# A change to a kernel

A Trainium2 kernel in raw Bass. Each change is traced through the code before it is run; then its result is given, and at the end why.

## The inputs

From the reference program:

~~~python
D_MODEL = 2048
BATCH = 1
SEQ = 256
DEPTH = 1
GRID_W = 64
CTX_LEN = 256
EPS = 1e-6
N_MOD = 6
D_MIX = D_MODEL
D_FOURIER = D_MIX // 2
N_FOURIER_GROUPS = 4
FOURIER_GROUP = D_FOURIER // N_FOURIER_GROUPS
D_SSM = D_MIX - D_FOURIER
SSM_HEAD_DIM = 64
SSM_HEADS = D_SSM // SSM_HEAD_DIM
SSM_GROUPS = 2
SSM_STATE = 128
SSM_CONV = 3
SSM_CHUNK = 128
D_BC = SSM_GROUPS * SSM_STATE
D_XBC = D_SSM + 2 * D_BC
OFF_Z = D_FOURIER
OFF_XBC = OFF_Z + D_SSM
OFF_DT = OFF_XBC + D_XBC
D_IN_PROJ = OFF_DT + 2 * SSM_HEADS
PEER_HEADS = 8
PEER_TOPK = 16
PEER_N_KEYS = 128
PEER_EXPERTS = PEER_N_KEYS * PEER_N_KEYS
PEER_KEY_DIM = 128
PEER_HALF = PEER_KEY_DIM // 2
PEER_TOKEN_BLOCK = 128
kernel_name = 'fourier_ssd_peer_hybrid_dit'
~~~

The reference program's inputs, by name, type and shape:

~~~text
x: float32 [1, 256, 2048]
c: float32 [1, 2048]
ctx: float32 [1, 256, 2048]
c_ctx: float32 [2048]
w_mod: float32 [1, 2048, 12288]
b_mod: float32 [1, 12288]
g_pre_mix: float32 [1, 2048]
g_post_mix: float32 [1, 2048]
g_pre_ffn: float32 [1, 2048]
g_post_ffn: float32 [1, 2048]
w_in: float32 [1, 2048, 3616]
w_fmix: float32 [1, 4, 256, 256]
conv_w: float32 [1, 3, 1536]
conv_b: float32 [1, 1536]
dt_bias_f: float32 [1, 16]
dt_bias_b: float32 [1, 16]
a_log_f: float32 [1, 16]
a_log_b: float32 [1, 16]
d_skip_f: float32 [1, 16]
d_skip_b: float32 [1, 16]
ssm_norm_w: float32 [1, 1024]
w_out: float32 [1, 2048, 2048]
w_query: float32 [1, 2048, 1024]
sub_keys_1: float32 [1, 8, 128, 64]
sub_keys_2: float32 [1, 8, 128, 64]
expert_u: float32 [1, 16384, 2048]
expert_v: float32 [1, 16384, 2048]
~~~

## The kernel

This version passes the check below. Parts that the changes do not touch are left out, as marked.

~~~python
from contextlib import ExitStack
import concourse.bass as bass
from concourse import mybir
F32 = mybir.dt.float32
U32 = mybir.dt.uint32
ALU = mybir.AluOpType
ACT = mybir.ActivationFunctionType
AX = mybir.AxisListType
P = 128
D = 2048
KT = D // P
NQ = 512
EPS = 1e-6
HEADS, HD = 16, 64
OFF_XBC, OFF_DT = 2048, 3584
XBLK, BBLK, NBLK = 8, 10, 12
GROUPS = 4
NF = 129
PH = 8
TOPK = 16
NKEYS = 128
UNITS = 2 * PH
GR = 4
NU = 8
EARLY = 5
# ... lines 26 to 44 stand in the diff
C_C, C_CTX, C_BMOD, C_GPM, C_GQM, C_GPF, C_GQF, C_CW, C_CB, C_NW = 0, 16, 32, 128, 144, 160, 176, 192, 228, 240
NCOL = 248
K_ID, K_ONE, K_TU, K_TL, K_MF, K_MB = range(6)
NCST = 6
KIB = 256
RING = ([("in", OFF_XBC + n * NQ) for n in range(3)]
# ... lines 51 to 59 left out
PIECES = 4
# ... lines 61 to 63 left out
LATE = 5
# ... lines 65 to 71 left out
KEYS_AFTER, PAIRS_AFTER = 1, 5
FIRST_KEYS_AFTER, FIRST_PAIRS_AFTER, FIRST_WEIGHTS_AFTER = 4, 9, 3
WEIGHTS_AFTER = 15
# ... lines 75 to 86 stand in the diff
        PS = ctx.enter_context(nc.psum_tensor("PS", [P, 8, NQ], F32))
        def sem(name):
            return ctx.enter_context(nc.semaphore(name))
        def at(kib, words):
            assert int(kib * KIB) + words <= 207 * KIB
            return arena[:, int(kib * KIB):int(kib * KIB) + words]
# ... lines 93 to 96 left out
        xrow = [at(64 + 8 * t, D) for t in range(2)]
# ... lines 98 to 117 left out
        BT = at(156, 1024).rearrange("p (g t) -> p g t", g=2)
# ... lines 119 to 124 left out
        Grow = [at(96, D), at(104, D), at(170, D), at(80, D)]
        h2T = [at(80 + 8 * t, D).rearrange("p (k t) -> p k t", k=KT) for t in range(2)]
        keys = at(152, 2048).rearrange("p (h n) -> p h n", h=PH)
        qT = at(162, 2048).rearrange("p (h t) -> p h t", h=PH)
# ... lines 129 to 143 stand in the diff
        misc = at(187.5, 896)
        temp = at(191, 16 * KIB)
        modrow = [temp[:, 512 * i:512 * i + 512] for i in range(2)]
# ... lines 147 to 154 left out
        rows_dram = nc.dram_tensor("tail_rows", (64, P), F32, kind="Internal").ap()
        cum_dram = nc.dram_tensor("cum_rows", (P, P), F32, kind="Internal").ap()
# ... lines 157 to 160 left out
        used = [0]
        def small(n, space=misc, dtype=F32):
            a = used[0]
            used[0] += n
            assert used[0] <= 896
            return space.bitcast(dtype)[:, a:a + n] if dtype != F32 else space[:, a:a + n]
        cols = small(NCOL)
# ... lines 168 to 171 left out
        ssq, rstd = small(4), small(4)
        gsq, grs = small(4), small(4)
        ysq, yss = small(8), small(2)
        xsq, fsq, fss = small(2), small(8), small(2)
        warm = small(1)
# ... lines 177 to 184 stand in the diff
        exu = exv.bitcast(U32)
# ... lines 186 to 194 stand in the diff
        def per_head(v, d, t):
            return dth(v)[:, d, t, :].unsqueeze(2).to_broadcast([P, HEADS, HD])
# ... lines 197 to 231 left out
        dram_out, grow_in = sem("dram_out"), sem("grow_in")
        x1_ready, h2_ready = [sem(n) for n in (
            "x1_ready", "h2_ready")]
# ... lines 235 to 244 stand in the diff
        nmax_ready, eexp_ready, idx_ready, gate_ready = sem("nmax_ready"), sem("eexp_ready"), sem("idx_ready"), sem("gate_ready")
        u_used, v_used, coef_ready = sem("u_used"), sem("v_used"), sem("coef_ready")
        gelu_ready, coef_done, route_step = [sem(n) for n in (
            "gelu_ready", "coef_done", "route_step")]
        tailc_ready, dtpart_ready = sem("tailc_ready"), sem("dtpart_ready")
        fsq_ready, out_ready, out_done = [sem(n) for n in (
            "fsq_ready", "out_ready", "out_done")]
        block = ctx.enter_context(nc.Block())
        def chain(eng, order):
            count = [0]
            def step(ins):
                count[0] += 1
                ins.then_inc(order, 1)
                eng.wait_ge(order, count[0])
# ... lines 259 to 261 left out
        def _(sp):
            wide = {"in": w_in, "out": w_out, "query": w_query}
            def ring_load(j):
# ... lines 265 to 275 left out
                name, c0 = RING[j]
                src = wide[name].rearrange("(k p) n -> p k n", p=P)[:, :, c0:c0 + NQ]
                for i in range(PIECES):
                    part = slice(i * KT // PIECES, (i + 1) * KT // PIECES)
                    sp.dma_start(wring[j % 2][:, part], src[:, part]).then_inc(ring_in[j % 2], 16)
            def first_piece(i):
                part = slice(i * KT // PIECES, (i + 1) * KT // PIECES)
                src = w_in.rearrange("(k p) n -> p k n", p=P)[:, part, OFF_XBC:OFF_XBC + NQ]
                sp.dma_start(wring[R_XBC][:, part], src).then_inc(piece_in[i], 16)
            def chunk_load(c):
# ... lines 286 to 290 left out
                c0 = D + c * NQ if c < 4 else (c - 4) * NQ
# ... lines 292 to 311 left out
            def decay_load(i):
                c, d = divmod(i, 2)
                r0 = 64 * d + HEADS * c
                src = cum_dram[r0:r0 + HEADS, :].rearrange("h l -> (h l)").unsqueeze(0).to_broadcast([P, HEADS * P])
# ... lines 316 to 320 left out
            def grow_load(v):
                src = rows_dram[KT * v:KT * v + KT, :].rearrange("k p -> (k p)").unsqueeze(0).to_broadcast([P, D])
# ... lines 323 to 339 left out
            sp.dma_start(dft, dft_in).then_inc(late_in, 16)
# ... lines 341 to 348 left out
            for t in range(2):
                sp.dma_start(xrow[t], x[t * P:(t + 1) * P, :]).then_inc(row_in[t], 16)
# ... lines 351 to 355 left out
            sp.wait_ge(keys_zero, 1)
            sp.dma_start(keys[0:64, :, 0:NKEYS], k1t).then_inc(keys_in, 16)
# ... lines 358 to 387 stand in the diff
            for i in range(2):
                for s in range(2):
# ... lines 390 to 392 left out
            def tail_load(s, half, k, slots=tail_slot):
                src = w_mod[k * P:(k + 1) * P, half * 1024 + 4096:half * 1024 + 5120]
                nc.gpsimd.dma_start(slots[s], src).then_inc(tail_in[s], 16)
# ... lines 396 to 447 left out
                pool.wait_ge(tail_used, 6 * KT if n < LATE else 6 * KT + n - LATE + 1)
                tail_load(n % LATE, 6 + n // KT, n % KT, tail_late)
# ... lines 450 to 458 stand in the diff
                if n < U_EARLY:
                    if n == EARLY - 1:
                        pool.wait_ge(h2_ready, 2)
                    if n >= EARLY:
                        pool.wait_ge(u_used, n - EARLY + 1)
                    gather(expert_u, early[n % EARLY], early_in[n % EARLY], n)
                    return
                if n == U_EARLY:
                    pool.wait_ge(q_ps, UNITS)
                if n >= U_EARLY + NU:
                    pool.wait_ge(u_used, n - NU + 1)
# ... lines 470 to 508 stand in the diff
            A = nc.scalar.activation
            act.wait_ge(small_in, 16 * N_SMALL)
            A(s2[:, :, 0], cols[:, C_C:C_C + KT], ACT.Silu).then_inc(s2_ready, 1)
            A(s2[:, :, 1], cols[:, C_CTX:C_CTX + KT], ACT.Silu).then_inc(s2_ready, 1)
            for t in range(4):
# ... lines 514 to 516 left out
                A(square_out, (xrow + ctxrow)[t], ACT.Square, accum_out=ssq[:, t:t + 1]).then_inc(ssq_ready, 1)
                act.wait_ge(var_ready, t + 1)
                A(rstd[:, t:t + 1], rstd[:, t:t + 1], ACT.Sqrt).then_inc(std_ready, 1)
            def hT_out(t):
                for q in range(4):
                    act.wait_ge(xt_ps, 4 * t + q + 1)
                    A(hT[:, t // 2, 4 * q:4 * q + 4, (t % 2) * P:(t % 2 + 1) * P],
                      PS[:, 4 + q, :].rearrange("p (k t) -> p k t", k=4), ACT.Copy).then_inc(ht_evac, 1)
# ... lines 525 to 690 left out
            def softmax_exp(u):
                p = u % 2
                act.wait_ge(nmax_ready, u + 1)
                A(eexp[p], tops[p], ACT.Exp, bias=nmax[:, p:p + 1], accum_out=esum[:, p:p + 1]).then_inc(eexp_ready, 1)
            h2T_out(0)
            for u in range(UNITS):
                t, h = divmod(u, PH)
                act.wait_ge(q_ps, u + 1)
                A(qT[:, h, t * P:(t + 1) * P], PS[:, 4 + u % 2, 0:P], ACT.Copy).then_inc(q_evac, 1)
# ... lines 700 to 707 left out
            scores_out(UNITS - 1)
            softmax_exp(1)
            def slots_out(blk):
# ... lines 711 to 721 stand in the diff
                    act.wait_ge(g_ps, b - 1)
                o = oh2[b % 2]
                for i in range(BATCH):
                    ins = A(o[:, i, :], iota128, ACT.Abs, bias=eT[:, 1, b * BATCH + i:b * BATCH + i + 1])
                step(ins)
# ... lines 727 to 729 left out
                ins.then_inc(oh2_ready, 1)
            def g_out(b):
                blk, t = divmod(b * BATCH, P)
                act.wait_ge(g_ps, b + 1)
                A(G[blk][:, :, t:t + BATCH], PS[:, 6 + b % 2, :].rearrange("p (t i) -> p i t", t=BATCH), ACT.Copy).then_inc(g_evac, 1)
            def diagonal(m):
                if m >= DIAGS:
                    act.wait_ge(v_used, m - DIAGS + 1)
                A(diag_slot[m % DIAGS], ident, ACT.Copy, scale=coef[:, m:m + 1]).then_inc(coef_ready, 1)
            def unit(u):
                p = u % BUF
                for g in range(TOPK // GR):
                    act.wait_ge(u_used, u * TOPK + GR * (g + 1))
                    if g == 0:
                        act.wait_ge(gate_ready, u + 1)
                    A(gelu[:, p, GR * g:GR * g + GR], dots[:, p, GR * g:GR * g + GR], ACT.Gelu).then_inc(gelu_ready, 1)
                    act.wait_ge(gelu_ready, u * (TOPK // GR) + g + 1)
                    for j in range(GR * g, GR * g + GR):
                        n = u * TOPK + j
                        A(coef[:, n:n + 1], gelu[:, p, j:j + 1], ACT.Copy, scale=gate[:, p, j:j + 1]).then_inc(coef_done, 1)
                    act.wait_ge(coef_done, u * TOPK + GR * (g + 1))
                    if g == 0 and 1 <= u < UNITS - 1:
                        softmax_exp(u + 1)
                    first = u * TOPK + GR * g
                    for n in range(first, first + GR):
                        for m in V_AT.get(n + 6, []):
                            diagonal(m)
                    for n in range(first, first + GR):
                        if n == T_AT:
                            slots_out(0)
                            coef_out(0)
                        if n == T_MORE:
                            slots_out(1)
                        if n + 4 in G_AT:
# ... lines 764 to 770 stand in the diff
                diagonal(m)
            for b in range(BATCHES):
# ... lines 773 to 794 stand in the diff
            step = chain(dve, dve_order)
            V = nc.vector
            tt, stt, ts = V.tensor_tensor, V.scalar_tensor_tensor, V.tensor_scalar
            step(V.memset(s2pad, 0.0))
            step(V.memset(tails[:, 2 * KT:4 * KT], 0.0))
            dve.wait_ge(s2_ready, 2)
            V.tensor_copy(s2pad[:, :, 0:2], s2).then_inc(s2pad_ready, 1)
            def normalise(t):
                r = rstd[:, t:t + 1]
                dve.wait_ge(ssq_ready, t + 1)
                ts(r, ssq[:, t:t + 1], 1.0 / D, EPS, ALU.mult, ALU.add).then_inc(var_ready, 1)
# ... lines 806 to 809 left out
                ts(xn[t % 2], (xrow + ctxrow)[t], r, None, ALU.mult).then_inc(xn_ready, 1)
# ... lines 811 to 843 left out
            def tail_tiles(n0, n1):
                for n in range(n0, n1):
                    half, k = divmod(n, KT)
                    slot = n % (MORE_TAILS if half < 4 else TAILS)
                    times = n // MORE_TAILS + 1 if half < 4 else 4 * KT // MORE_TAILS + (n - 4 * KT) // TAILS + 1
                    if half >= 6:
                        slot = (n - 6 * KT) % LATE
                        times = 4 * KT // MORE_TAILS + (2 * KT // TAILS if slot < TAILS else 0) + (n - 6 * KT) // LATE + 1
                    dve.wait_ge(tail_in[slot], 16 * times)
                    acc, tile = tail_acc[half], (tail_slot if half < 4 else tail_mid if half < 6 else tail_late)[slot]
# ... lines 854 to 861 left out
            def conv(b):
# ... lines 863 to 866 left out
                src, mid = convin[b % 2], convmid[b % 2][:, 0:ns, :]
# ... lines 868 to 873 left out
            for k in range(KT):
                for s in range(2):
                    ts(hT[:, s, k, :], hT[:, s, k, :], shf[:, k, s:s + 1], None, ALU.add).then_inc(ht_shift, 1)
                if k == KT // 2 - 1:
                    dve.wait_ge(beta_ps, 2)
                    V.tensor_copy(beta, PS[:, 5, 0:P].rearrange("p (b s) -> p b s", b=AHEAD)[:, :, 0:2]).then_inc(beta_ready, 1)
            for b in range(NBLK):
                conv(b)
                if b == DT_AT + 1:
# ... lines 883 to 887 left out
                    stt(dt_abs, dt_raw, -1.0, dt_raw, ALU.mult, ALU.min).then_inc(exp_in, 1)
                    dve.wait_ge(ln_ready, 1)
                    step(stt(dt, dt_raw, 0.0, dt_abs, ALU.max, ALU.add))
                    for d in range(2):
                        ea = rowv[:, 32 + 16 * d:48 + 16 * d].unsqueeze(1).to_broadcast([P, 4, HEADS])
# ... lines 893 to 898 stand in the diff
                tail_tiles(sum(TAIL_QUOTA[:b]), sum(TAIL_QUOTA[:b + 1]))
            def h3(a):
                return a.rearrange("p (h l) -> p h l", h=HEADS)
            def d_make(i):
# ... lines 903 to 907 left out
                stt(h3(E[d]), h3(E[d]), 0.0, mask, ALU.min, ALU.add).then_inc(d_ready, 1)
            def m_make(i):
# ... lines 910 to 913 left out
                for g in range(2):
                    gt = GT[:, g, c, :].unsqueeze(1).to_broadcast([P, 8, P])
                    tt(e4[:, g], e4[:, g], gt, ALU.mult).then_inc(m_ready, 1)
# ... lines 917 to 1049 left out
            go = chain(dve, route_step)
# ... lines 1051 to 1056 left out
            def pick_keys(u):
                dve.wait_ge(sc_evac, u + 1 if u <= 1 else UNITS)
                go(V.tensor_copy(s_cur, scores[u // PH][:, u % PH, :]))
                for a in range(2):
                    top16(v12[:, a, :], i12[:, a, :], s_cur[:, a * NKEYS:(a + 1) * NKEYS], s_cut)
                go(V.tensor_copy(i12f, i12))
                c3 = cand.rearrange("p (a b) -> p a b", a=TOPK)
                go(tt(c3, v12[:, 0, :].unsqueeze(2).to_broadcast([P, TOPK, TOPK]),
                      v12[:, 1, :].unsqueeze(1).to_broadcast([P, TOPK, TOPK]), ALU.add))
            def pick_pairs(u):
                p, top = u % 2, tops[u % 2]
                top16(top, pos, cand, cand_cut)
                ts(nmax[:, p:p + 1], top[:, 0:1], -1.0, None, ALU.mult).then_inc(nmax_ready, 1)
                go(ts(posh[:, 0, :], pos, 4, None, ALU.logical_shift_right))
                go(ts(posh[:, 1, :], pos, TOPK - 1, None, ALU.bitwise_and))
                for a in range(2):
                    go(tt(onehot, posh[:, a, :].unsqueeze(2).to_broadcast([P, TOPK, TOPK]),
                          iota16.unsqueeze(1).to_broadcast([P, TOPK, TOPK]), ALU.is_equal))
# ... lines 1075 to 1081 stand in the diff
                go(V.reciprocal(esum[:, p:p + 1], esum[:, p:p + 1]))
                ts(gate[:, u % BUF, :], eexp[p], esum[:, p:p + 1], None, ALU.mult).then_inc(gate_ready, 1)
                dve.wait_ge(gate_ready, u + 1)
            def dot(n):
                u, j = divmod(n, TOPK)
# ... lines 1087 to 1092 stand in the diff
                    dve.wait_ge(u_in[s], 16 * ((n - U_EARLY) // NU + 1))
                V.tensor_tensor_reduce(out=rows, in0=rows, in1=h2row[u // PH], scale=1.0,
                                       scalar=0.0, op0=ALU.mult, op1=ALU.add,
                                       accum_out=dots[:, u % BUF, j:j + 1]).then_inc(u_used, 1)
            keys_after = {FIRST_KEYS_AFTER: 1} | {TOPK * (r - 1) + KEYS_AFTER: r for r in range(2, UNITS)}
            pairs_after = {FIRST_PAIRS_AFTER: 1} | {TOPK * (r - 1) + PAIRS_AFTER: r for r in range(2, UNITS)}
# ... lines 1099 to 1144 stand in the diff
                if n in keys_after:
                    pick_keys(keys_after[n])
                if n in pairs_after:
# ... lines 1148 to 1166 stand in the diff
            M = nc.tensor.matmul
            def ring_wait(j):
# ... lines 1169 to 1274 left out
            for b in range(AHEAD, NBLK + 2):
# ... lines 1276 to 1294 left out
                if b == DT_AT + 4:
                    pe.wait_ge(cum_ready, 1)
                    nc.tensor.transpose(PS[:, 5, 0:P], cum, ident).then_inc(cum_ps, 1)
                if b == DT_AT + 2:
# ... lines 1299 to 1304 stand in the diff
            def half_chunk(j):
                c, t = divmod(j, 2)
# ... lines 1307 to 1480 left out
            def key_scores(u):
# ... lines 1482 to 1487 left out
                M(PS[:, 6 + u % 2, 0:256], qT[:, h, t * P:(t + 1) * P], keys[:, h, :], start=True, stop=True).then_inc(sc_ps, 1)
            h2_transposes(0)
            for u in range(UNITS):
# ... lines 1491 to 1494 left out
                    key_scores(max(u - 1, 0))
                if u == H2T_AT:
# ... lines 1497 to 1537 stand in the diff
                if n == T_MORE:
                    slot_transposes(1)
                for m in V_AT[n]:
# ... lines 1541 to 1543 left out
            coef_transpose(1)
            for b in range(BATCHES):
# ... lines 1546 to 1553 stand in the diff
def _layout(i):
    import numpy as np
    f = np.float32
    n = np.arange(P)
    upper = (n[:, None] <= n[None, :])
    cst = np.stack([np.eye(P), np.ones((P, P)), upper, upper.T, np.where(upper, 0, MASKED),
# ... lines 1560 to 1563 left out
    dft = waves.reshape(2, P, 3, 256).transpose(1, 0, 2, 3).astype(f)
    conv_w = np.asarray(i["conv_w"][0]).reshape(3, NBLK, P).transpose(2, 1, 0).reshape(P, 3 * NBLK)
    cols = np.concatenate([_columns(i["c"]), _columns(i["c_ctx"]), _columns(i["b_mod"]), _columns(i["g_pre_mix"]),
                           _columns(i["g_post_mix"]), _columns(i["g_pre_ffn"]), _columns(i["g_post_ffn"]),
                           conv_w, _columns(i["conv_b"]), _columns(i["ssm_norm_w"])], axis=1)
    rows = np.concatenate([np.asarray(i[k]).reshape(-1) for k in ("dt_bias_f", "dt_bias_b", "a_log_f", "a_log_b",
# ... lines 1570 to 1580 stand in the diff
    from concourse.bass_utils import run_bass_kernel_spmd
    nc = bacc.Bacc("TRN2", target_bir_lowering=False, num_devices=1)
    arrays, args = {}, []
    for name, a in zip(NAMES, _layout(inputs)):
# ... lines 1585 to 1590 left out
~~~

## The check

Each version is built for the chip and then run in the instruction-level simulator with its race detector on. The run must end, and the outputs must be finite and agree with the reference within bounds. A version can fail by a data race, a semaphore race, a deadlock, NaN or inf, wrong values, a read of memory that it has not written, or a refusal by the build. The simulator fills memory that was never written with NaN and refuses most reads of bytes that still belong to an earlier tile.

## Change 1, to the kernel above

~~~diff
--- before.py
+++ after.py
@@ -26,19 +26,27 @@
 U_EARLY = 20
 BUF = 4
 PARTS = 4
-GC, DC = 1280, 768
+HALF = D // 2
 BLK = PH * TOPK
+DENSE = UNITS - 2
+N_DENSE = DENSE * TOPK
+SLOTS = [BLK, N_DENSE - BLK]
 BATCH = 4
 BATCHES = P // BATCH
-V_SLOTS, V_MORE = 3, 5
-TILES = 5
+V_SLOTS = 4
+TILES = 4
+LAST_TILES = 3
 DIAGS = 5
-V_SPREAD, V_PE = 88, 96
-V_AT = {n: [m for m in range(V_SPREAD) if 28 + 5 * m // 2 == n] for n in range(UNITS * TOPK)}
+V_SPREAD, V_PE = 86, 96
+V_AT = {n: [m for m in range(V_SPREAD) if 28 + 9 * m // 4 == n] for n in range(N_DENSE)}
 G_AT = {146 + 2 * b: b for b in range(BATCHES)}
-T_AT, T_MORE = 140, 238
-V_LATE = {1: [88, 89, 90], 5: [91], 9: [92], 13: [93], 17: [94], 21: [95]}
-GAIN_AT, CLOSE_AT = 200, 250
+T_AT, T_MORE = 140, 214
+V_LATE = {1: [86, 87, 88, 89], 5: [90], 9: [91], 13: [92], 17: [93], 21: [94], 25: [95]}
+ITEMS = [x for i in range(2 * TOPK) for x in (("u", N_DENSE + i), ("pair", V_PE + 2 * i))]
+ITEMS += [x for i in range(2 * TOPK) for x in (("pair", V_PE + 4 * TOPK + 2 * i), ("full", N_DENSE + i))]
+N_RING = 4
+ROWS = [m for kind, i in ITEMS for m in {"u": [], "pair": [i, i + 1], "full": [i]}[kind]]
+GAIN_AT = 200
 TAILS, MORE_TAILS = 4, 8
 MASKED = -1e30
 LOWEST = -3.0e38
@@ -75,12 +83,9 @@
 STATES = [(2, 0), (3, 0), (3, 1), (2, 1), (0, 0), (1, 1)]
 def xbc_bank(b):
     return b if b < AHEAD else 6 if b == AHEAD else b % 2
-def v_place(m):
-    if m < V_PE:
-        return m % V_SLOTS, m // V_SLOTS + 1
-    s = (m - V_PE) % V_MORE
-    return s, (V_PE // V_SLOTS if s < V_SLOTS else 0) + (m - V_PE) // V_MORE + 1
-def build(nc, x, ctx_in, w_mod, w_in, w_fmix, w_out, w_query, k1t, k2t, expert_u, expert_left, expert_right,
+def ring_count(k):
+    return 16 * U_EARLY // EARLY + sum(32 if kind == "pair" else 16 for kind, _ in ITEMS[k % N_RING:k + 1:N_RING])
+def build(nc, x, ctx_in, w_mod, w_in, w_fmix, w_out, w_query, k1t, k2t, expert_u, expert_v,
           cols_in, rows_in, cst_in, dft_in, iota_in, out):
     with ExitStack() as ctx:
         arena = ctx.enter_context(nc.sbuf_tensor("arena", [P, 207 * KIB], F32))
@@ -129,15 +134,20 @@
         scores = [at(k, 2048).rearrange("p (u n) -> p u n", u=PH) for k in (96, 170)]
         uslot = [at(8 * s, D) for s in range(NU)]
         early = [at(k, D) for k in (112, 120, 128, 191, 104)]
-        vslot = [at(k, GC) for k in (152, 157, 191, 144, 162)]
-        tile = [at(k, DC) for k in (196, 175, 149, 204, 167)]
-        acc = [at(k, GC) for k in (170, 199)]
+        vslot = [at(64 + 4 * s, HALF) for s in range(V_SLOTS)]
+        bring = [at(k, D) for k in (152, 64, 72, 199)]
+        tile = [at(k, HALF) for k in (191, 195, 172, 178)]
+        acc = [at(168, HALF), at(160, D)]
         G = [at(k, P * P).rearrange("p (i t) -> p i t", i=P) for k in (80, 0)]
-        oh1, oh2 = [[at(162 + 4 * a + 2 * b, BATCH * P).rearrange("p (t i) -> p t i", t=BATCH) for b in range(2)] for a in range(2)]
+        oh1, oh2 = [[at(160 + 4 * a + 2 * b, BATCH * P).rearrange("p (t i) -> p t i", t=BATCH) for b in range(2)] for a in range(2)]
         eT, coefT = at(180.5, 2 * P).rearrange("p (a t) -> p a t", a=2), at(181.5, P)
-        e_all = [at(k, 2 * BLK) for k in (206, 183)]
+        e_all = [at(k, 2 * BLK) for k in (168, 169)]
         coef, idx = at(185, 2 * BLK), at(186, 2 * BLK).bitcast(U32)
-        squares, squares_right, grown, grown_last = [at(k, GC) for k in (88, 116)], [at(110 + 3 * b, DC) for b in range(2)], [at(96 + 3 * b, DC) for b in range(2)], at(102, GC)
+        idx_left = at(182.75, N_DENSE).bitcast(U32)
+        x1row = [at(88 + 8 * t, D) for t in range(2)]
+        squares = [at(104 + 4 * b, HALF) for b in range(4)]
+        grown = [at(120 + 8 * b, D) for b in range(2)]
+        x1_dram = nc.dram_tensor("x1_rows", (2 * P, D), F32, kind="Internal").ap()
         dft = at(178, 1536).rearrange("p (b m n) -> p b m n", b=2, m=3)
         diag_slot = [at(178 + 0.5 * s, P) for s in range(DIAGS)]
         cst = at(184, NCST * P).rearrange("p (m n) -> p m n", m=NCST)
@@ -177,8 +187,10 @@
         nmax = small(2)
         esum = small(2)
         beta = small(2 * AHEAD).rearrange("p (b s) -> p b s", s=2)
-        fixed = small(48 + P)
-        iota16, sel32, iota128 = fixed[:, 0:16], fixed[:, 16:48], fixed[:, 48:48 + P]
+        fixed = small(48)
+        iota16, sel32 = fixed[:, 0:16], fixed[:, 16:48]
+        iota128 = small(P)
+        tops, eexp = [[small(TOPK) for _ in range(2)] for _ in range(2)]
         pairs = at(182, 3 * BUF * TOPK).rearrange("p (v b k) -> p v b k", v=3, b=BUF)
         gate, dots, gelu = [pairs[:, i] for i in range(3)]
         exv = ex[:, 1152:1408]
@@ -186,9 +198,8 @@
         v12 = exv[:, 0:32].rearrange("p (a k) -> p a k", a=2)
         i12 = exu[:, 32:64].rearrange("p (a k) -> p a k", a=2)
         i12f = exv[:, 64:96].rearrange("p (a k) -> p a k", a=2)
-        tops, pos = [exv[:, 96:112], exv[:, 224:240]], exu[:, 112:128]
+        pos = exu[:, 112:128]
         posh = exu[:, 128:160].rearrange("p (a k) -> p a k", a=2)
-        eexp = [exv[:, 192:208], exv[:, 208:224]]
         ident, ones = cst[:, K_ID, :], cst[:, K_ONE, :]
         def dth(v):
             return v.rearrange("p (d t h) -> p d t h", d=2, t=4)
@@ -235,10 +246,12 @@
         h2T_ps, h2T_evac, q_ps, q_evac, keys_zero, sc_ps, sc_evac = [sem(n) for n in (
             "h2T_ps", "h2T_evac", "q_ps", "q_evac", "keys_zero", "sc_ps", "sc_evac")]
         u_in = [sem(f"u_in{s}") for s in range(NU)]
-        v_in = [sem(f"v_in{s}") for s in range(V_MORE)]
+        v_in = [sem(f"v_in{s}") for s in range(V_SLOTS)]
+        blk_done = sem("blk_done")
+        right_added = sem("right_added")
         tile_in = [sem(f"tile_in{s}") for s in range(TILES)]
-        slots_ps, slots_evac, oh1_ready, oh2_ready, oh2c_ready = [sem(n) for n in (
-            "slots_ps", "slots_evac", "oh1_ready", "oh2_ready", "oh2c_ready")]
+        slots_ps, slots_evac, oh1_ready, oh2_ready = [sem(n) for n in (
+            "slots_ps", "slots_evac", "oh1_ready", "oh2_ready")]
         g_ps, g_evac, tile_used, row_added = [sem(n) for n in (
             "g_ps", "g_evac", "tile_used", "row_added")]
         early_in = [sem(f"early_in{s}") for s in range(EARLY)]
@@ -358,30 +371,33 @@
             sp.dma_start(keys[64:P, :, NKEYS:2 * NKEYS], k2t).then_inc(keys_in, 16)
             for j in range(R_QUERY, len(RING)):
                 ring_load(j)
+            for t in range(2):
+                sp.wait_ge(x1_ready, t + 1)
+                sp.dma_start(x1_dram[t * P:(t + 1) * P, :], xrow[t]).then_inc(dram_out, 16)
             def tile_load(i):
                 if i == 0:
                     sp.wait_ge(u_used, U_EARLY)
-                elif i == 1:
+                elif i == 2:
                     sp.wait_ge(idx_ready, UNITS)
-                elif i == 2:
-                    sp.wait_ge(u_used, UNITS * TOPK)
                 elif i == 3:
-                    sp.wait_ge(slots_ps, 3)
-                elif i == 4:
                     sp.wait_ge(g_ps, 2 * BATCHES)
-                else:
+                    sp.wait_ge(v_used, V_PE)
+                elif i >= TILES:
                     sp.wait_ge(tile_used, i - TILES + 1)
-                src = expert_right.rearrange("(a b) n -> a b n", b=NKEYS)[:, i, :]
+                src = expert_v.rearrange("(a b) n -> a b n", b=NKEYS)[:, i, HALF:D]
                 sp.dma_start(tile[i % TILES], src).then_inc(tile_in[i % TILES], 16)
             for i in range(NKEYS):
                 tile_load(i)
                 if i == NKEYS // 2:
                     grow_load(3)
+                    sp.wait_ge(dram_out, 80)
+                    for t in range(2):
+                        sp.dma_start(x1row[t], x1_dram[t * P:(t + 1) * P, :]).then_inc(grow_in, 16)
             for i in range(2 * PARTS):
                 t, q = divmod(i, PARTS)
-                part = slice(*((0, NQ), (NQ, 2 * NQ), (2 * NQ, GC), (GC, D))[q])
+                part = slice(q * D // PARTS, (q + 1) * D // PARTS)
                 sp.wait_ge(out_ready, i + 1)
-                sp.dma_start(out[t * P:(t + 1) * P, part], xrow[t][:, part]).then_inc(out_done, 16)
+                sp.dma_start(out[t * P:(t + 1) * P, part], x1row[t][:, part]).then_inc(out_done, 16)
             sp.wait_ge(out_done, 2 * PARTS * 16)
         @block.gpsimd
         def _(pool):
@@ -450,9 +466,10 @@
             pool.wait_ge(tail_used, 8 * KT)
             pool.wait_ge(yt_ps, 2)
             nc.gpsimd.memset(keys, 0.0).then_inc(keys_zero, 1)
-            def gather(table, slot, arrived, n):
-                nc.gpsimd.indirect_dma_start(slot, None, table, bass.IndirectOffsetOnAxis(ap=idx[:, n:n + 1], axis=0),
+            def gather(table, slot, arrived, n, rows=idx):
+                nc.gpsimd.indirect_dma_start(slot, None, table, bass.IndirectOffsetOnAxis(ap=rows[:, n:n + 1], axis=0),
                                              ).then_inc(arrived, 16)
+            expert_half = expert_v.rearrange("e (s n) -> (e s) n", s=2)
             def gather_u(n):
                 if n % TOPK == 0:
                     pool.wait_ge(idx_ready, n // TOPK + 1)
@@ -470,39 +487,58 @@
                 s = (n - U_EARLY) % NU
                 gather(expert_u, uslot[s], u_in[s], n)
             def gather_v(m):
-                s, times = v_place(m)
                 if m == 0:
+                    pool.wait_ge(dram_out, 80)
+                if m >= V_SLOTS:
+                    pool.wait_ge(v_used, m - V_SLOTS + 1)
+                gather(expert_half, vslot[m % V_SLOTS], v_in[m % V_SLOTS], m, idx_left)
+            def item_load(k):
+                kind, i = ITEMS[k]
+                slot, arrived = bring[k % N_RING], early_in[k % N_RING]
+                if k == 0:
                     pool.wait_ge(sc_ps, UNITS)
-                if V_SLOTS <= m < V_PE + V_SLOTS:
-                    pool.wait_ge(v_used, m - V_SLOTS + 1)
-                elif m == V_PE + V_SLOTS:
-                    pool.wait_ge(u_used, UNITS * TOPK)
-                elif m == V_PE + V_SLOTS + 1:
-                    pool.wait_ge(g_ps, 2 * BATCHES)
-                elif m >= V_PE + V_MORE:
-                    pool.wait_ge(row_added, m - V_PE - V_MORE + 1)
-                gather(expert_left, vslot[s], v_in[s], m)
+                elif k in (1, 2):
+                    pool.wait_ge(v_used, V_PE)
+                elif k == 3:
+                    pool.wait_ge(idx_ready, UNITS)
+                if k >= N_RING:
+                    before, j = ITEMS[k - N_RING]
+                    if before == "u":
+                        pool.wait_ge(u_used, j + 1)
+                    else:
+                        pool.wait_ge(row_added, ROWS.index(j + 1 if before == "pair" else j) + 1)
+                if kind == "u" and i % TOPK == 0:
+                    pool.wait_ge(idx_ready, i // TOPK + 1)
+                if kind == "pair":
+                    gather(expert_half, slot[:, 0:HALF], arrived, i, idx_left)
+                    gather(expert_half, slot[:, HALF:D], arrived, i + 1, idx_left)
+                else:
+                    gather(expert_u if kind == "u" else expert_v, slot, arrived, i)
             def first_halves(b):
                 blk, t = divmod(b * BATCH, P)
                 pool.wait_ge(slots_evac, {0: 1, 1: 3}[blk])
+                if b == 0:
+                    pool.wait_ge(sc_ps, UNITS)
                 if b >= 2:
                     pool.wait_ge(g_ps, b - 1)
+                used = slice(0, SLOTS[blk])
                 for i in range(BATCH):
-                    ins = nc.gpsimd.tensor_scalar(oh1[b % 2][:, i, :], iota128, eT[:, 0, t + i:t + i + 1], None, ALU.is_equal)
+                    ins = nc.gpsimd.tensor_scalar(oh1[b % 2][used, i, :], iota128[used], eT[used, 0, t + i:t + i + 1], None, ALU.is_equal)
                 ins.then_inc(oh1_ready, 1)
             pool.wait_ge(col_ps, 8)
-            for n in range(UNITS * TOPK):
+            for n in range(N_DENSE):
                 gather_u(n)
                 for m in V_AT[n]:
                     gather_v(m)
                 if n in G_AT:
                     first_halves(G_AT[n])
+            item_load(0)
             for b in range(BATCHES):
                 first_halves(BATCHES + b)
                 for m in V_LATE.get(b, []):
                     gather_v(m)
-            for m in range(V_PE, UNITS * TOPK):
-                gather_v(m)
+            for k in range(1, len(ITEMS)):
+                item_load(k)
         @block.scalar
         def _(act):
             step = chain(act, act_order)
@@ -711,11 +747,12 @@
                 act.wait_ge(slots_ps, 2 * blk + 1)
                 if blk:
                     act.wait_ge(oh1_ready, BATCHES)
-                A(eT[:, 0, :], PS[:, 5, 0:P], ACT.Copy)
-                A(eT[:, 1, :], PS[:, 5, P:2 * P], ACT.Copy, scale=1.0 if blk else -1.0).then_inc(slots_evac, 1)
+                used = slice(0, SLOTS[blk])
+                A(eT[used, 0, :], PS[used, 2, 0:P], ACT.Copy)
+                A(eT[used, 1, :], PS[used, 2, P:2 * P], ACT.Copy, scale=1.0 if blk else -1.0).then_inc(slots_evac, 1)
             def coef_out(blk):
                 act.wait_ge(slots_ps, 2 * blk + 2)
-                A(coefT, PS[:, 4, 0:P], ACT.Copy).then_inc(slots_evac, 1)
+                A(coefT[0:SLOTS[blk], :], PS[0:SLOTS[blk], 3, 0:P], ACT.Copy).then_inc(slots_evac, 1)
             def second_halves(b):
                 act.wait_ge(slots_evac, 2)
                 if b >= 2:
@@ -764,7 +801,7 @@
                             second_halves(G_AT[n + 4])
                         if n in G_AT:
                             g_out(G_AT[n])
-            for u in range(UNITS):
+            for u in range(DENSE):
                 unit(u)
             coef_out(1)
             for m in V_LATE[1]:
@@ -773,22 +810,27 @@
                 g_out(BATCHES + b)
                 for m in V_LATE.get(b + 2, []) if b else []:
                     diagonal(m)
-            def square(dst, src, col):
-                A(dst, src, ACT.Square, accum_out=fsq[:, col:col + 1]).then_inc(fsq_ready, 1)
+            for u in range(DENSE, UNITS):
+                unit(u)
+            def square(b, src, col):
+                A(squares[b], src, ACT.Square, accum_out=fsq[:, col:col + 1]).then_inc(fsq_ready, 1)
             def last_root(blk):
                 act.wait_ge(var_ready, ROOT_F + blk + 1)
                 A(fss[:, blk:blk + 1], fss[:, blk:blk + 1], ACT.Sqrt).then_inc(std_ready, 1)
             act.wait_ge(row_added, BLK - V_PE)
             act.wait_ge(tile_used, NKEYS // 2)
-            square(squares[0], acc[0], 0)
-            A(warm, ones[:, 0:1], ACT.Sqrt)
-            act.wait_ge(tile_used, NKEYS)
-            for blk in range(2):
-                square(squares_right[blk][:, 0:NQ], PS[:, 3 + blk, :], 4 * blk + 1)
-                square(squares_right[blk][:, NQ:DC], PS[:, 5 + blk, 0:DC - NQ], 4 * blk + 2)
+            square(0, acc[0], 0)
+            A(warm, ident[:, 0:1], ACT.Sqrt)
+            act.wait_ge(row_added, len(ROWS))
+            act.wait_ge(tile_used, NKEYS - LAST_TILES)
+            square(1, acc[1][:, 0:HALF], 4)
+            act.wait_ge(blk_done, 1)
+            square(2, PS[:, 2:4, :].rearrange("p b n -> p (b n)"), 1)
             last_root(0)
-            act.wait_ge(row_added, UNITS * TOPK - V_PE)
-            square(squares[1], acc[1], 4)
+            for h in range(2):
+                act.wait_ge(right_added, h + 1)
+                part = slice(HALF + h * NQ, HALF + (h + 1) * NQ)
+                A(squares[3][:, h * NQ:(h + 1) * NQ], acc[1][:, part], ACT.Square, accum_out=fsq[:, 5 + h:6 + h]).then_inc(fsq_ready, 1)
             last_root(1)
         @block.vector
         def _(dve):
@@ -893,6 +935,7 @@
                         stt(dth(adt)[:, d], dth(dt)[:, d], -1.0, ea, ALU.mult, ALU.mult).then_inc(adt_ready, 1)
                 if b == DT_AT + 3:
                     dve.wait_ge(cum_ready, 1)
+                    ts(iota128, PS[:, 6, 256:384], -1.0, None, ALU.add)
                     tt(wst, PS[:, 6, 128:256], cum, ALU.subtract).then_inc(exp_in, 1)
                     dve.wait_ge(dec_ready, 3)
                     tt(wst, wst, dt, ALU.mult).then_inc(wst_ready, 1)
@@ -1075,7 +1118,12 @@
                     go(tt(onehot, onehot, i12f[:, a, :].unsqueeze(1).to_broadcast([P, TOPK, TOPK]), ALU.mult))
                     go(V.tensor_reduce(e_all[a][:, u * TOPK:(u + 1) * TOPK], onehot, AX.X, ALU.add))
                 e1, e2 = [e[:, u * TOPK:(u + 1) * TOPK] for e in e_all]
-                stt(idx[:, u * TOPK:(u + 1) * TOPK], e1, float(NKEYS), e2, ALU.mult, ALU.add).then_inc(idx_ready, 1)
+                at_u = slice(u * TOPK, (u + 1) * TOPK)
+                if u < DENSE:
+                    go(stt(idx[:, at_u], e1, float(NKEYS), e2, ALU.mult, ALU.add))
+                    ts(idx_left[:, at_u], idx[:, at_u], 1, None, ALU.logical_shift_left).then_inc(idx_ready, 1)
+                else:
+                    stt(idx[:, at_u], e1, float(NKEYS), e2, ALU.mult, ALU.add).then_inc(idx_ready, 1)
             def weights(u):
                 p = u % 2
                 dve.wait_ge(eexp_ready, u + 1)
@@ -1087,6 +1135,10 @@
                 if n < U_EARLY:
                     rows = early[n % EARLY]
                     dve.wait_ge(early_in[n % EARLY], 16 * (n // EARLY + 1))
+                elif n >= N_DENSE:
+                    k = ITEMS.index(("u", n))
+                    rows = bring[k % N_RING]
+                    dve.wait_ge(early_in[k % N_RING], ring_count(k))
                 else:
                     s = (n - U_EARLY) % NU
                     rows = uslot[s]
@@ -1099,46 +1151,68 @@
             weights_after = {FIRST_WEIGHTS_AFTER: 0} | {TOPK * (r - 1) + WEIGHTS_AFTER: r for r in range(1, UNITS)}
             def second_halves(b):
                 t = b * BATCH - P
+                used = slice(0, SLOTS[1])
                 if b == BATCHES:
                     dve.wait_ge(slots_evac, 4)
                 dve.wait_ge(g_ps, b - 1)
                 for i in range(BATCH):
-                    ins = ts(oh2[b % 2][:, i, :], iota128, eT[:, 1, t + i:t + i + 1], coefT[:, t + i:t + i + 1], ALU.is_equal, ALU.mult)
-                ins.then_inc(oh2c_ready, 1)
-            def add_row(m):
+                    ins = ts(oh2[b % 2][used, i, :], iota128[used], eT[used, 1, t + i:t + i + 1], coefT[used, t + i:t + i + 1],
+                             ALU.is_equal, ALU.mult)
+                ins.then_inc(oh2_ready, 1)
+            def add_row(m, row):
                 a = acc[m // BLK]
-                s, times = v_place(m)
                 c = coef[:, m:m + 1]
-                dve.wait_ge(v_in[s], 16 * times)
                 if m == V_PE:
                     dve.wait_ge(v_used, V_PE)
-                    ins = stt(a, vslot[s], c, PS.rearrange("p b n -> p (b n)")[:, 0:GC], ALU.mult, ALU.add)
+                    ins = stt(a, row, c, PS[:, 0:2, :].rearrange("p b n -> p (b n)"), ALU.mult, ALU.add)
                 elif m == BLK:
-                    ins = ts(a, vslot[s], c, None, ALU.mult)
+                    dve.wait_ge(g_ps, 2 * BATCHES)
+                    ins = ts(a[:, 0:HALF], row, c, None, ALU.mult)
+                elif m < N_DENSE:
+                    ins = stt(a[:, 0:HALF], row, c, a[:, 0:HALF], ALU.mult, ALU.add)
+                elif m == N_DENSE:
+                    ts(a[:, HALF:D], row[:, HALF:D], c, None, ALU.mult)
+                    ins = stt(a[:, 0:HALF], row[:, 0:HALF], c, a[:, 0:HALF], ALU.mult, ALU.add)
                 else:
-                    ins = stt(a, vslot[s], c, a, ALU.mult, ALU.add)
+                    ins = stt(a, row, c, a, ALU.mult, ALU.add)
                 ins.then_inc(row_added, 1)
-                dve.wait_ge(row_added, m - V_PE + 1)
-            def right_gains(blk):
-                dve.wait_ge(fsq_ready, 2 * blk + 3)
-                tt(grown[blk][:, 0:NQ], PS[:, 3 + blk, :], Grow[3][:, GC:GC + NQ], ALU.mult)
-                step(tt(grown[blk][:, NQ:DC], PS[:, 5 + blk, 0:DC - NQ], Grow[3][:, GC + NQ:D], ALU.mult))
+                dve.wait_ge(row_added, ROWS.index(m) + 1)
+            def item(k):
+                kind, i = ITEMS[k]
+                if kind == "u":
+                    dot(i)
+                    return
+                row = bring[k % N_RING]
+                dve.wait_ge(coef_done, i + 2 if kind == "pair" else i + 1)
+                dve.wait_ge(early_in[k % N_RING], ring_count(k))
+                if kind == "full":
+                    add_row(i, row)
+                else:
+                    add_row(i, row[:, 0:HALF])
+                    add_row(i + 1, row[:, HALF:D])
             def close(blk):
                 f = fss[:, blk:blk + 1]
-                left = (acc[0], grown_last)[blk]
-                dve.wait_ge(fsq_ready, {0: 3, 1: 6}[blk])
-                step(V.tensor_reduce(f, fsq[:, 4 * blk:4 * blk + 3], AX.X, ALU.add))
+                dve.wait_ge(fsq_ready, {0: 3, 1: 5}[blk])
+                n = {0: 2, 1: 3}[blk]
+                step(V.tensor_reduce(f, fsq[:, 4 * blk:4 * blk + n], AX.X, ALU.add))
                 ts(f, f, 1.0 / D, EPS, ALU.mult, ALU.add).then_inc(var_ready, 1)
+                if blk:
+                    for h in range(2):
+                        part = slice(HALF + h * NQ, HALF + (h + 1) * NQ)
+                        tt(grown[1][:, part], acc[1][:, part], Grow[3][:, part], ALU.mult)
+                else:
+                    tt(grown[0][:, HALF:D], PS[:, 2:4, :].rearrange("p b n -> p (b n)"), Grow[3][:, HALF:D], ALU.mult)
                 dve.wait_ge(std_ready, ROOT_F + blk + 1)
                 step(V.reciprocal(f, f))
-                for c0, c1 in ((0, NQ), (NQ, 2 * NQ), (2 * NQ, GC), (GC, D)):
-                    src = left[:, c0:c1] if c0 < GC else grown[blk]
-                    stt(xrow[blk][:, c0:c1], src, f, xrow[blk][:, c0:c1], ALU.mult, ALU.add).then_inc(out_ready, 1)
+                for q in range(PARTS):
+                    part = slice(q * D // PARTS, (q + 1) * D // PARTS)
+                    src = acc[0][:, part] if blk == 0 and q < PARTS // 2 else grown[blk][:, part]
+                    stt(x1row[blk][:, part], src, f, x1row[blk][:, part], ALU.mult, ALU.add).then_inc(out_ready, 1)
             pick_keys(0)
             x1_variance(1)
             pick_pairs(0)
             h2_make(1)
-            for n in range(UNITS * TOPK):
+            for n in range(N_DENSE):
                 dot(n)
                 if n in weights_after:
                     weights(weights_after[n])
@@ -1148,19 +1222,26 @@
                     pick_pairs(pairs_after[n])
             for b in range(BATCHES, 2 * BATCHES):
                 second_halves(b)
-            dve.wait_ge(coef_done, UNITS * TOPK)
-            for m in range(V_PE, UNITS * TOPK):
-                add_row(m)
-                if m == GAIN_AT:
+            pick_keys(UNITS - 1)
+            pick_pairs(UNITS - 1)
+            for k in range(len(ITEMS)):
+                item(k)
+                if ITEMS[k] == ("u", N_DENSE + TOPK - 1):
+                    weights(UNITS - 1)
+                if ITEMS[k] == ("pair", GAIN_AT):
                     dve.wait_ge(fsq_ready, 1)
                     dve.wait_ge(grow_in, 64)
-                    step(tt(acc[0], acc[0], Grow[3][:, 0:GC], ALU.mult))
-                if m == CLOSE_AT:
-                    dve.wait_ge(tile_used, NKEYS)
-                    right_gains(0)
-                    close(0)
-                    right_gains(1)
-            step(tt(grown_last, acc[1], Grow[3][:, 0:GC], ALU.mult))
+                    step(tt(acc[0], acc[0], Grow[3][:, 0:HALF], ALU.mult))
+                    dve.wait_ge(grow_in, 96)
+            dve.wait_ge(tile_used, NKEYS - LAST_TILES)
+            tt(grown[1][:, 0:HALF], acc[1][:, 0:HALF], Grow[3][:, 0:HALF], ALU.mult)
+            dve.wait_ge(blk_done, 1)
+            close(0)
+            for h in range(2):
+                part = slice(HALF + h * NQ, HALF + (h + 1) * NQ)
+                dve.wait_ge(blk_done, 2 + h)
+                tt(acc[1][:, part], acc[1][:, part], PS[:, 4 + h, :], ALU.add).then_inc(right_added, 1)
+            dve.wait_ge(right_added, 2)
             close(1)
         @block.tensor
         def _(pe):
@@ -1299,6 +1380,7 @@
                     pe.wait_ge(adt_ready, 2)
                     M(PS[:, 6, 0:64], cst[:, K_TU, :], adt[:, 0:64], start=True, stop=True)
                     M(PS[:, 6, 64:128], cst[:, K_TL, :], adt[:, 64:128], start=True, stop=True)
+                    M(PS[:, 6, 256:384], ones, cst[:, K_TU, :], start=True, stop=True)
                     M(PS[:, 6, 128:256], ones, adt, start=True, stop=True).then_inc(cum_ps, 1)
                 if b in (7, 9, 11):
                     column_sums((b - 7) // 2)
@@ -1497,41 +1579,36 @@
                     h2_transposes(1)
             key_scores(UNITS - 1)
             def expert_rows(m):
-                s, times = v_place(m)
-                pe.wait_ge(v_in[s], 16 * times)
+                pe.wait_ge(v_in[m % V_SLOTS], 16 * (m // V_SLOTS + 1))
                 pe.wait_ge(coef_ready, m + 1)
-                for c0 in range(0, GC, NQ):
-                    c1 = min(c0 + NQ, GC)
-                    ins = M(PS[:, c0 // NQ, 0:c1 - c0], diag_slot[m % DIAGS], vslot[s][:, c0:c1], start=(m == 0), stop=(m == V_PE - 1))
+                for b in range(2):
+                    ins = M(PS[:, b, :], diag_slot[m % DIAGS], vslot[m % V_SLOTS][:, b * NQ:(b + 1) * NQ], start=(m == 0), stop=(m == V_PE - 1))
                 ins.then_inc(v_used, 1)
             def slot_transposes(blk):
-                pe.wait_ge(idx_ready, PH * (blk + 1))
+                pe.wait_ge(idx_ready, (PH, DENSE)[blk])
                 if blk:
                     pe.wait_ge(slots_evac, 2)
-                part = slice(blk * BLK, (blk + 1) * BLK)
-                nc.tensor.transpose(PS[:, 5, 0:P], e_all[0][:, part], ident)
-                nc.tensor.transpose(PS[:, 5, P:2 * P], e_all[1][:, part], ident).then_inc(slots_ps, 1)
+                part = slice(blk * BLK, blk * BLK + SLOTS[blk])
+                nc.tensor.transpose(PS[0:SLOTS[blk], 2, 0:P], e_all[0][:, part], ident)
+                nc.tensor.transpose(PS[0:SLOTS[blk], 2, P:2 * P], e_all[1][:, part], ident).then_inc(slots_ps, 1)
             def coef_transpose(blk):
-                pe.wait_ge(coef_done, BLK * (blk + 1))
-                if blk:
-                    pe.wait_ge(slots_evac, 3)
-                nc.tensor.transpose(PS[:, 4, 0:P], coef[:, blk * BLK:(blk + 1) * BLK], ident).then_inc(slots_ps, 1)
+                pe.wait_ge(coef_done, blk * BLK + SLOTS[blk])
+                nc.tensor.transpose(PS[0:SLOTS[blk], 3, 0:P], coef[:, blk * BLK:blk * BLK + SLOTS[blk]], ident).then_inc(slots_ps, 1)
             def scatter(b):
                 pe.wait_ge(oh1_ready, b + 1)
-                pe.wait_ge(oh2_ready, b + 1) if b < BATCHES else pe.wait_ge(oh2c_ready, b - BATCHES + 1)
+                pe.wait_ge(oh2_ready, b + 1)
                 pe.wait_ge(g_evac, b - 1) if b >= 2 else pe.wait_ge(sc_evac, UNITS)
+                used = slice(0, SLOTS[b // BATCHES])
                 for i in range(BATCH):
-                    ins = M(PS[:, 6 + b % 2, i * P:(i + 1) * P], oh1[b % 2][:, i, :], oh2[b % 2][:, i, :], start=True, stop=True)
+                    ins = M(PS[:, 6 + b % 2, i * P:(i + 1) * P], oh1[b % 2][used, i, :], oh2[b % 2][used, i, :], start=True, stop=True)
                 ins.then_inc(g_ps, 1)
-            def all_experts(i):
-                pe.wait_ge(tile_in[i % TILES], 16 * (i // TILES + 1))
-                if i == 0:
-                    pe.wait_ge(g_evac, 2 * BATCHES)
-                for blk in range(2):
-                    for bank, c0, c1 in ((3 + blk, 0, NQ), (5 + blk, NQ, DC)):
-                        ins = M(PS[:, bank, 0:c1 - c0], G[blk][:, i, :], tile[i % TILES][:, c0:c1], start=(i == 0), stop=(i == NKEYS - 1))
-                ins.then_inc(tile_used, 1)
-            for n in range(UNITS * TOPK):
+            def all_experts(i, blk):
+                for h in range(2):
+                    ins = M(PS[:, 2 + 2 * blk + h, :], G[blk][:, i, :], tile[i % TILES][:, h * NQ:(h + 1) * NQ], start=(i == 0), stop=(i == NKEYS - 1))
+                    if i == NKEYS - 1 and blk + h:
+                        ins.then_inc(blk_done, 1)
+                return ins
+            for n in range(N_DENSE):
                 if n == T_AT:
                     slot_transposes(0)
                     coef_transpose(0)
@@ -1546,8 +1623,15 @@
                 scatter(BATCHES + b)
                 for m in V_LATE.get(b, []):
                     expert_rows(m)
-            for i in range(NKEYS):
-                all_experts(i)
+            pe.wait_ge(g_evac, 2 * BATCHES)
+            for i in range(NKEYS - LAST_TILES):
+                pe.wait_ge(tile_in[i % TILES], 16 * (i // TILES + 1))
+                all_experts(i, 0)
+                all_experts(i, 1).then_inc(tile_used, 1)
+            for blk in range(2):
+                for i in range(NKEYS - LAST_TILES, NKEYS):
+                    pe.wait_ge(tile_in[i % TILES], 16 * (i // TILES + 1))
+                    all_experts(i, blk)
 def _columns(v):
     import numpy as np
     return np.ascontiguousarray(np.asarray(v).reshape(-1, P).T)
@@ -1570,11 +1654,10 @@
                                                                   "d_skip_f", "d_skip_b")] + [np.zeros(32, f)])[None]
     keys = [np.asarray(i[k][0]).transpose(2, 0, 1) for k in ("sub_keys_1", "sub_keys_2")]
     arrays = [i["x"][0], i["ctx"][0], i["w_mod"][0], i["w_in"][0], i["w_fmix"][0], i["w_out"][0], i["w_query"][0],
-              keys[0], keys[1], i["expert_u"][0], i["expert_v"][0][:, :GC], i["expert_v"][0][:, GC:], cols, rows, cst, dft,
-              np.concatenate([np.broadcast_to(np.arange(TOPK, dtype=f), (P, TOPK)), (n[:, None] % 32 == np.arange(32)).astype(f),
-                              np.broadcast_to(n.astype(f), (P, P))], axis=1)]
+              keys[0], keys[1], i["expert_u"][0], i["expert_v"][0], cols, rows, cst, dft,
+              np.concatenate([np.broadcast_to(np.arange(TOPK, dtype=f), (P, TOPK)), (n[:, None] % 32 == np.arange(32)).astype(f)], axis=1)]
     return [np.ascontiguousarray(a) for a in arrays]
-NAMES = ["x", "ctx", "w_mod", "w_in", "w_fmix", "w_out", "w_query", "k1t", "k2t", "expert_u", "expert_left", "expert_right",
+NAMES = ["x", "ctx", "w_mod", "w_in", "w_fmix", "w_out", "w_query", "k1t", "k2t", "expert_u", "expert_v",
          "cols", "rows", "cst", "dft", "iota"]
 def kernel(**inputs):
     import concourse.bacc as bacc
~~~

### Trace

1. Hunks in order.
- Constants: HALF=1024, DENSE=14, N_DENSE=224, SLOTS=[128, 96]. V_SLOTS=4, TILES=4, LAST_TILES=3. ITEMS (128 entries) and ROWS are new.
- `v_place` goes and `ring_count` comes. There is one `expert_v` input.
- Arena: vslot, bring, tile, acc, oh1/oh2, e_all, idx_left, x1row, squares and grown are placed anew. `x1_dram` is added.
- Small area: iota128, tops and eexp are in `misc`.
- Semaphores: blk_done and right_added are added, oh2c_ready goes.
- SP: x1 spill and reload, new tile waits. Pool: half-row gathers, `item_load`, an added `sc_ps` wait.
- ACT: 96-row slots in banks 2 and 3, later units, new squares.
- DVE: iota128 from PSUM, idx_left, items, `close`. PE: a matmul for iota, banks 0-1 for rows, banks 2-5 for dense experts.
- Host: no split tables, no iota128 input.

2. iota128. `M(PS[:, 6, 256:384], ones, cst[:, K_TU, :])` gives column j the sum of `n0 <= n1`, which is j+1, and `ts(..., -1.0, ...)` gives j. It is issued before the matmul that increments `cum_ps`, and PE matmuls complete in order. Four matmuls share bank 6 in different columns, each with start=True, and none accumulates later, so cleared bits cost nothing.

3. Ring counts. Slots 0-3 each got four early loads, hence 64. k=0 is "u": 64+16=80. k=1 is a pair: 64+32=96. k=4: 64+16+16=96. k=64 is a pair in slot 0: 64+16*16+32=352. The slot's previous load is always consumed before the next (`u_used` j+1 or `row_added`). For bring[0] at 152-160 the first load waits on `sc_ps` 16, after the last read of `keys`. These counts agree.

4. Does the tail starve? The DVE needs `coef_done` 98 for pair 96, while ACT has finished units 0-13 (224). `weights(15)` comes after dot 239. ACT `unit(14)` with g=0 waits for u_used 228 and then runs `softmax_exp(15)`, before the DVE needs gate 16. Pairs end at row 223, so they never need unit 14. Full rows 224 and up follow all dots. No cycle appears.

5. x1row at 88-104 lies inside G[0] (80 + 0.5i KiB), i=16..47. The reload follows `tile_load(64)`, whose wait is tile_used 61, so those i are consumed. squares[0] at 104-108 (i=48..55) follows tile_used 64. squares[1..3] and grown reach 136 KiB, i<112, after tile_used 125. The last three tiles use i=125..127 at 142.5-144. That region is clear.

6. vslot at 64-80 lies on xrow. `pool.wait_ge(dram_out, 80)` covers the spill, which read xrow. The DVE's read in `h2_make(1)` is covered by `h2_ready` 2, waited for at n=4. bring[1], bring[2] wait for v_used 96. tile[2] at 172-176 lies in scores[1] (170-178), and it waits for idx_ready 16, after `pick_keys(15)`.

7. acc[1] at 160-168 lies on the one-hot buffers; m=128 waits for g_ps 64. The one-hot buffers lie on qT; Pool's first write waits for `sc_ps` 16, printed as `if b == 0: pool.wait_ge(sc_ps, UNITS)`. So qT is live until sc_ps 16, and every later write of a buffer on it must be ordered after that, directly or through other waits.

8. e_all is now at 168 and 169, 256 words (1 KiB) each. Before, it was at 206 and 183. qT stays `at(162, 2048)`, that is 162-170 KiB. With `"p (h t) -> p h t", h=PH` each head takes 256 words, 1 KiB: head 6 is 168-169 and head 7 is 169-170. So e_all[0][:, 0:16] is qT[:, 6, 0:16], and e_all[1][:, 0:16] is qT[:, 7, 0:16]. Is there a wait between the two uses?

9. Writers of e_all for u=0: DVE order is `pick_keys(0)`, `x1_variance(1)`, `pick_pairs(0)`, `h2_make(1)`. `pick_keys(0)` waits only for `sc_evac` 1 (`u + 1 if u <= 1 else UNITS`). `pick_pairs(0)` then does `tensor_reduce(e_all[a][:, 0:16], ...)` with no wait of its own on q_evac or sc_ps. The waits of `x1_variance(1)` are not printed.

10. Users of qT: ACT writes `qT[:, h, t*P:(t+1)*P]` after q_ps u+1, so units 6 and 7 write tokens 0-127 of heads 6 and 7. PE reads them in `key_scores(6)` and `key_scores(7)`. The PE loop calls `key_scores(max(u - 1, 0))`, so key_scores(7) belongs to the u=8 trip, after four unprinted lines where unit 8's query product would stand. Unit 8 is t=1 and needs h2T[1], which comes from `h2_make(1)`, issued on the DVE after `pick_pairs(0)`. On that reading key_scores(7) must follow the e_all write, and no order of ACT's unit 7 write rescues it. If ACT writes first, PE reads clobbered queries; if ACT writes later, e_all is lost for the slot transposes.

11. Could `x1_variance(1)` hide a wait that covers it? It would have to wait for all t=0 score products to finish. The wait in `pick_keys(0)` for only one evacuation shows routing starts while queries run. `pick_pairs(1)` at n=9 repeats the write at e_all[:, 16:32], still before any DVE wait for sc_evac 16; that wait first comes in `pick_keys(2)`. Inside `gather_u` the early gathers wait only for idx_ready, h2_ready and u_used; the q_ps 16 wait comes at n=20. So nothing printed orders the DVE writes against ACT's writes or PE's reads of those bytes. Both sides are written, so the fill of memory does not come first.

12. Other places. scores[1] 170-178 does not meet e_all (168-170). `right_added` orders the right half of acc[1] before ACT squares it. 96-partition transposes start at partition 0 and are legal. The `misc` total cannot be formed from the printed lines; it grows by 64 words against an assert of 896.

13. Weighing. The overlap of e_all with heads 6 and 7 of qT is met early, during routing of unit 0, and the printed waits leave it open. Wrong numbers may follow, but the unordered accesses would be reported first. Remaining doubt lies in the unprinted waits of `x1_variance(1)` and the PE loop. The forecast is a data race between the DVE's e_all writes and ACT/PE use of qT.

Verdict before the run: it fails with a data race (chance of passing: 14 in 100).

### Result

The version failed with a data race.

~~~text
RaceCondition: Single-core race (core 0)
WRITE(arena) without proper synchronization with prior op READ(arena) which is PE instruction #1174, but this WRITE is only synchronized with PE instructions through #1090.
Prior Instruction I-9304 :  PE Matmult wait:S[sc_evac]>=5 out=[dt.float32@PS_set+3072:[[4096, 128], [1, 256]]] in=[dt.float32@arena_set+40448:[[52992, 128], [1, 256]], dt.float32@arena_set+43008:[[52992, 128], [1, 128]]] start_tensor_calc=True stop_tensor_calc=True tile_size=(128, 128) tile_position=(0, 0)  update:S[sc_ps]++1
Current Instruction I-5784 : DVE TensorReduce wait:S[route_step]>=50 out=[dt.float32@arena_set+43024:[[52992, 128], [1, 16]]] in=[dt.float32@arena_set+51328:[[52992, 128], [16, 16], [1, 16]]] op=AluOpType.add axis=AxisListType.X  update:S[route_step]++1
~~~

## Trying a fix

Steps 8 to 11 found it. Word 43008 is `qT[:, 6, 0:128]` at 168 KiB, read by `key_scores(6)` on PE; 43024 is `e_all[0][:, 16:32]`, written by the DVE in `pick_pairs(1)`. Placement, not a wait, is needed: 206 and 183, with `idx` doubled in place.

~~~diff
--- before.py
+++ after.py
@@ -142,7 +142,6 @@
         oh1, oh2 = [[at(160 + 4 * a + 2 * b, BATCH * P).rearrange("p (t i) -> p t i", t=BATCH) for b in range(2)] for a in range(2)]
         eT, coefT = at(180.5, 2 * P).rearrange("p (a t) -> p a t", a=2), at(181.5, P)
-        e_all = [at(k, 2 * BLK) for k in (168, 169)]
+        e_all = [at(k, 2 * BLK) for k in (206, 183)]
         coef, idx = at(185, 2 * BLK), at(186, 2 * BLK).bitcast(U32)
-        idx_left = at(182.75, N_DENSE).bitcast(U32)
         x1row = [at(88 + 8 * t, D) for t in range(2)]
         squares = [at(104 + 4 * b, HALF) for b in range(4)]
@@ -249,4 +248,5 @@
         v_in = [sem(f"v_in{s}") for s in range(V_SLOTS)]
         blk_done = sem("blk_done")
+        left_ready = sem("left_ready")
         right_added = sem("right_added")
         tile_in = [sem(f"tile_in{s}") for s in range(TILES)]
@@ -467,6 +467,6 @@
             pool.wait_ge(yt_ps, 2)
             nc.gpsimd.memset(keys, 0.0).then_inc(keys_zero, 1)
-            def gather(table, slot, arrived, n, rows=idx):
-                nc.gpsimd.indirect_dma_start(slot, None, table, bass.IndirectOffsetOnAxis(ap=rows[:, n:n + 1], axis=0),
+            def gather(table, slot, arrived, n):
+                nc.gpsimd.indirect_dma_start(slot, None, table, bass.IndirectOffsetOnAxis(ap=idx[:, n:n + 1], axis=0),
                                              ).then_inc(arrived, 16)
             expert_half = expert_v.rearrange("e (s n) -> (e s) n", s=2)
@@ -492,5 +492,6 @@
                 if m >= V_SLOTS:
                     pool.wait_ge(v_used, m - V_SLOTS + 1)
-                gather(expert_half, vslot[m % V_SLOTS], v_in[m % V_SLOTS], m, idx_left)
+                pool.wait_ge(left_ready, m // TOPK + 1)
+                gather(expert_half, vslot[m % V_SLOTS], v_in[m % V_SLOTS], m)
             def item_load(k):
                 kind, i = ITEMS[k]
@@ -511,6 +512,7 @@
                     pool.wait_ge(idx_ready, i // TOPK + 1)
                 if kind == "pair":
-                    gather(expert_half, slot[:, 0:HALF], arrived, i, idx_left)
-                    gather(expert_half, slot[:, HALF:D], arrived, i + 1, idx_left)
+                    pool.wait_ge(left_ready, (i + 1) // TOPK + 1)
+                    gather(expert_half, slot[:, 0:HALF], arrived, i)
+                    gather(expert_half, slot[:, HALF:D], arrived, i + 1)
                 else:
                     gather(expert_u if kind == "u" else expert_v, slot, arrived, i)
@@ -1120,9 +1122,5 @@
                 e1, e2 = [e[:, u * TOPK:(u + 1) * TOPK] for e in e_all]
                 at_u = slice(u * TOPK, (u + 1) * TOPK)
-                if u < DENSE:
-                    go(stt(idx[:, at_u], e1, float(NKEYS), e2, ALU.mult, ALU.add))
-                    ts(idx_left[:, at_u], idx[:, at_u], 1, None, ALU.logical_shift_left).then_inc(idx_ready, 1)
-                else:
-                    stt(idx[:, at_u], e1, float(NKEYS), e2, ALU.mult, ALU.add).then_inc(idx_ready, 1)
+                stt(idx[:, at_u], e1, float(NKEYS), e2, ALU.mult, ALU.add).then_inc(idx_ready, 1)
             def weights(u):
                 p = u % 2
@@ -1215,4 +1213,8 @@
             for n in range(N_DENSE):
                 dot(n)
+                if n % TOPK == TOPK - 1:
+                    done = slice(n + 1 - TOPK, n + 1)
+                    dve.wait_ge(idx_ready, n // TOPK + 1)
+                    ts(idx[:, done], idx[:, done], 1, None, ALU.logical_shift_left).then_inc(left_ready, 1)
                 if n in weights_after:
                     weights(weights_after[n])
~~~

Both `e_all` places served before the change. `bring[3]` reaches 206 only after `idx_ready` 16 and Pool's `g_ps` waits. Each shift follows all 16 dots of its unit, so its `expert_u` gathers have landed. Row m needs at most dot m+15, while its gather stands at n of at least 28+2m, so `left_ready` closes no cycle. One semaphore is added. A second fault hidden by this early stop, in the rebuilt tail, is the main risk. Chance of passing: 70 in 100.

The patched version failed with a semaphore race.

~~~text
SemaphoreRace: DVE (I-7880) waits for semaphore $199 grow_in >= 64, which can be met by SP (I-332) (incremented it to 64) and also by SP (I-335) (incremented it to 96): on hardware the wait may pass after either.
~~~

### A second try, on top of the first

The data race on 43024 is no longer reported; a second fault that it hid now shows. The DVE's `dve.wait_ge(grow_in, 64)` guards `Grow[3]`. `grow_load(3)` brings the fourth 16, hence 64, but the change makes SP issue two `x1row` loads on the same semaphore right behind it, for 80 and 96, with no wait for the DVE between them. Those increments are ordered neither after the DVE's wait nor after the completion of `grow_load(3)`, since the loads may finish in any order over the DMA engines; 64 can therefore be reached with part of `Grow[3]` missing. The message names SP's I-332 for 64 and I-335 for 96. Only the full 96 proves all three landed. The repair moves the existing wait for 96 in front of the gain and drops the wait for 64. A separate semaphore would also do, but costs one more.

~~~diff
--- before.py
+++ after.py
@@ -1233,7 +1233,6 @@
                 if ITEMS[k] == ("pair", GAIN_AT):
                     dve.wait_ge(fsq_ready, 1)
-                    dve.wait_ge(grow_in, 64)
+                    dve.wait_ge(grow_in, 96)
                     step(tt(acc[0], acc[0], Grow[3][:, 0:HALF], ALU.mult))
-                    dve.wait_ge(grow_in, 96)
             dve.wait_ge(tile_used, NKEYS - LAST_TILES)
             tt(grown[1][:, 0:HALF], acc[1][:, 0:HALF], Grow[3][:, 0:HALF], ALU.mult)
~~~

The wait for 96 covers all loads on `grow_in` and nothing increments it afterwards, so no early pass remains. The two `x1row` loads wait only for `dram_out` 80 and SP's place after `tile_load(64)`, which no DVE work after pair 200 feeds, so no cycle arises. Other shared counts, `oh2_ready`, `early_in` and `blk_done`, read as ordered. The risk left is a further fault in the tail, or in `dram_out`, whose earlier waits are partly left out. Chance of passing: 80 in 100.

The patched version passed the check.

The run confirms that both reported races are gone; it was not made on a chip. The patch cures both faults. It gives up the separate `idx_left` buffer: `idx` is doubled in place after each unit's dots, at the price of `left_ready`. The gain at pair 200 now also waits for both `x1row` loads, which it does not read. That 64 is the fourth `grow_load` rests on left-out increments, though the message fits. No run tested a hunk of the first try alone; the last run differs from the one before it only in the waits on `grow_in`. The first try says "Placement, not a wait, is needed", which is too strong: the race needs an order between the accesses, or places that do not overlap. That a wait would not do rests on the left-out PE lines of step 10, and no run tried one. With `e_all[1]` back at 183 KiB, `idx_left` at 182.75 to 183.625 KiB would overlap it, so the move alone would not do either.

## Why change 1 failed

A write must be ordered after every earlier read of its bytes. Before the change `e_all` lay at 206 and 183 KiB, off `qT`, so its early writes needed no wait for the score matmuls. The Trainium skill's architecture overview says that engines run independently and calls unsynchronised access a real hazard, so a chip could score with overwritten queries (not run).

The second rule concerns a wait for at least a count. A further increment is safe if it is ordered after the wait or after the increments that the wait counted. The `x1row` loads were neither. Before the change they did not exist, and nothing followed `grow_load(3)` on `grow_in`. The Trainium skill's DMA page gives the same arithmetic: when DMAs in flight share a semaphore, a later one's early engine completions can fill the count. A chip could then scale `acc[0]` with a partly loaded `Grow[3]` (not run).

The trace in hindsight. The forecast named the first failure rightly. Steps 8 to 11 decided it; step 11 even names `pick_pairs(1)` and `e_all[:, 16:32]`, the bytes reported. Step 13 places the overlap "during routing of unit 0", but the reported write belongs to unit 1. Step 10 partly guesses at left-out PE lines, and steps 9 and 11 leave the unprinted waits of `x1_variance(1)` open. The result shows that no unprinted wait before unit 1's write covers that read. Step 7 is wrong in a detail that does not touch the fault: `oh1[0]` at 160 to 162 KiB lies below `qT`, and only the other three one-hot buffers lie on it. The trace did not examine `dve.wait_ge(grow_in, 64)`: step 5 follows the reload's bytes but not its semaphore, and that second fault showed once the first was cured. The patched version needed both repairs.

To carry over. When a buffer moves to a new arena address, convert it to words, list every view over those words, and check that each use of the bytes is over before the next view writes them: every write must be ordered, directly or through other waits, after the earlier reads and writes of the same bytes, here the score matmuls that read `qT`. When a change adds increments to an existing semaphore, recheck every wait for a smaller count on it.
